# A change to a kernel

A Trainium2 kernel in Tile. Each change is traced through the code before it is run; then its result is given, and at the end why.

## The inputs

From the reference program:

~~~python
D_MODEL = 1024
BATCH = 1
SEQ = 256
DEPTH = 1
CHUNK = 64
D_POOL = D_MODEL // 2
POOL_WINDOWS = (2, 4, 8, 16)
POOL_GROUPS = len(POOL_WINDOWS)
POOL_GROUP_DIM = D_POOL // POOL_GROUPS
D_CONV = D_MODEL // 2
CONV_WIDTH = 3
D_IN = D_POOL + 3 * D_CONV + 2 * D_MODEL
N_KEYS = 128
N_EXPERTS = N_KEYS * N_KEYS
PEER_HEADS = 8
PEER_QUERY_DIM = 256
PEER_HALF = PEER_QUERY_DIM // 2
PEER_TOPK = 16
PEER_TOKEN_BLOCK = 128
RMS_EPS = 1e-6
DEPTH_2 = 2
N_A_LAYERS = DEPTH_2 // 2
N_B_LAYERS = DEPTH_2 - N_A_LAYERS
MEM_LEN = 256
MEM_HEADS = 4
MEM_HEAD_DIM = 64
MEM_W = MEM_HEADS * MEM_HEAD_DIM
MIX_W = D_MODEL
MAIN_W = MIX_W - MEM_W
GLA_HEADS = 4
GLA_DV = MAIN_W // GLA_HEADS
GLA_DK = GLA_DV // 2
GLA_RANK = 16
GLA_GATE_NORM = 16.0
GLA_CHUNK = 16
NSA_HEADS = 12
NSA_GROUPS = 4
NSA_HEAD_DIM = MAIN_W // NSA_HEADS
NSA_REP = NSA_HEADS // NSA_GROUPS
CMP_BLOCK = 32
CMP_STRIDE = 16
CMP_HIDDEN = 128
SEL_BLOCK = 64
SEL_TOPK = 16
WINDOW = 512
Q_BLOCK = 64
REL_BUCKETS = 32
def setup_inputs(seed=0):
    out = dict(first_inputs(seed))
    for name, value in second_inputs(seed + 1).items():
        if name != "x":
            out[name + "_2"] = value
    return out
def setup_inputs(seed=0):
    import zlib
    import numpy as np
    out = dict(_drawn_inputs(seed))
    spreads = {}
    factors = {'pool_scale': 3.101,
     'norm_mix_2': 5.157,
     'norm_mem_2': 8.0,
     'norm_ffn_2': 4.96,
     'conv_b_2': 8.0,
     'gla_b_gate_2': 8.0,
     'gla_out_norm_2': 8.0,
     'kv_norm_2': 8.0,
     'cmp_pos_2': 20.031,
     'cmp_b1_2': 200.0,
     'cmp_b2_2': 200.0,
     'final_norm_2': 22.917,
     'rel_bias_2': 3.903}
    for name, (base, spread) in spreads.items():
        noise = np.random.default_rng([zlib.crc32(name.encode()), seed]).standard_normal(out[name].shape)
        drawn = base * np.exp(spread * noise) if base else spread * noise
        out[name] = jnp.asarray(drawn.astype(out[name].dtype))
    for name, factor in factors.items():
        out[name] = (out[name] * factor).astype(out[name].dtype)
    return out
~~~

## The kernel

This version passes the check below. Parts that the changes do not touch are left out, as marked.

~~~python
import numpy as np
from contextlib import ExitStack
import concourse.bass as bass
import concourse.tile as tile
from concourse import mybir
from concourse.masks import make_identity
F32 = mybir.dt.float32
F32R = mybir.dt.float32r
U32 = mybir.dt.uint32
AF = mybir.ActivationFunctionType
OP = mybir.AluOpType
AX = mybir.AxisListType
PSUM = bass.MemoryType.PSUM
T = 256
# ... lines 15 to 117 left out
class Pair:
    def __init__(self, h, l):
        self.h, self.l = h, l
    def hi(self, i):
        return self.h[i // 4][:, i % 4]
    def lo(self, i):
        return self.l[i // 4][:, i % 4]
# ... lines 125 to 132 left out
class Flow:
# ... lines 134 to 137 left out
    def load(self, n):
        while len(self.raw) < min(n, len(self.srcs)):
            raw = self.k.wr.tile([128, 1024], F32, name="raw")
            src = self.srcs[len(self.raw)]
            self.k.nc.sync.dma_start(raw[:, :src.shape[-1]], src)
            self.raw.append(raw)
    def high(self, n):
        while len(self.hl) < min(n, len(self.srcs)):
            i = len(self.hl)
            self.load(i + 1)
            m = self.srcs[i].shape[-1]
            hi = self.k.wh.tile([128, 1024], F32R, name="whi", bufs=4)
            self.k.nc.scalar.activation(hi[:, :m], self.raw[i][:, :m], AF.Copy)
            self.hl.append([hi, None])
    def low(self, n):
        for i in range(max(self.c - 1, 0), min(n, len(self.srcs))):
            if self.hl[i] is not None and self.hl[i][1] is None:
                m = self.srcs[i].shape[-1]
                lo = self.k.wh.tile([128, 1024], F32R, name="wlo")
                self.k.nc.vector.tensor_sub(lo[:, :m], self.raw[i][:, :m], self.hl[i][0].bitcast(F32)[:, :m])
                self.hl[i][1] = lo
    def next(self):
        n = self.c
        self.c += 1
        self.load(n + 4)
        w = self.hl[n]
        self.hl[n] = None
        return w
    def finish(self):
        self.high(self.c + 2)
        self.low(self.c + 2)
        self.high(self.c + 3)
    def at(self, d, *fs):
        self.due.setdefault(self.t + d, []).extend(fs)
    def pe(self, d, *fs):
        self.mms.setdefault(self.t + d, []).extend(fs)
    def now(self, f):
        self.pe(-1, f)
    def late(self, d, *fs):
        self.end.setdefault(self.t + d, []).extend(fs)
    def beat(self):
        t = self.t
        self.t += 1
        for f in self.due.pop(t, []):
            f()
        for f in self.mms.setdefault(t, []):
            f()
        del self.mms[t]
    def rest(self):
        for f in self.end.pop(self.t - 1, []):
            f()
    def tick(self, unit=None, *then):
        if unit is not None:
            w = self.next()
            unit(*w)
        self.beat()
        if then:
            self.at(0, *then)
        if unit is not None:
            self.finish()
        self.rest()
    def halves(self, one, two, *then):
        w = self.next()
        one(*w)
        self.beat()
        two(*w)
        self.beat()
        if then:
            self.at(0, *then)
        self.finish()
        self.rest()
    def both(self, unit):
        w, v = self.next(), self.next()
        unit(w, v)
        self.beat()
        self.high(self.c + 1)
        self.low(self.c + 1)
        self.rest()
    def done(self):
        return self.c == len(self.srcs) and not self.due and not self.mms and not self.end
    def chain(self, d, *fs):
        for i, f in enumerate(fs):
            self.at(d + i, f)
class K:
    def __init__(self, ctx, tc, A, srcs):
        self.ctx, self.tc, self.nc, self.A = ctx, tc, tc.nc, A
        nc = self.nc
        self.const = ctx.enter_context(tc.tile_pool(name="const", bufs=1, side="left"))
        self.wr = ctx.enter_context(tc.tile_pool(name="wr", bufs=3, side="left"))
        self.wh = ctx.enter_context(tc.tile_pool(name="wh", bufs=3, side="left"))
        self.xop = ctx.enter_context(tc.tile_pool(name="xop", bufs=2, side="left"))
        self.ps = ctx.enter_context(tc.tile_pool(name="ps", bufs=4, space=PSUM))
        self.pa = ctx.enter_context(tc.tile_pool(name="pa", bufs=1, space=PSUM))
        c = self.const
        self.vecs = c.tile(list(A["vecs"].shape), F32, name="vecs")
        nc.scalar.dma_start(self.vecs, A["vecs"])
        self.ones = c.tile([128, 128], F32, name="ones")
        nc.vector.memset(self.ones, 1.0 / D)
        self.ident = c.tile([128, 128], F32, name="ident")
        make_identity(nc, self.ident)
# ... lines 238 to 246 stand in the diff
        return self.vecs[:, o + i:o + i + 1]
    def bank(self, shape):
        return self.ps.tile(shape, F32, name="bank")
    def accs(self, shape):
        return [self.pa.tile(shape, F32, name=f"acc{i}") for i in range(4)]
    def mm3(self, out, wh, wl, xh, xl, first, last, skip=False):
        mm = self.nc.tensor.matmul
        mm(out, wh, xh, start=first, stop=False, skip_group_check=skip)
        mm(out, wh, xl, start=False, stop=False, skip_group_check=skip)
        mm(out, wl, xh, start=False, stop=last, skip_group_check=skip)
    def unit(self, out, X, n=128, part=slice(0, 8), order=range(8)):
        def f(hi, lo):
            for i in range(8)[part]:
                kt = order[i]
                s = slice(kt * n, (kt + 1) * n)
                self.mm3(out, hi[:, s], lo[:, s], X.hi(kt), X.lo(kt), i == 0, i == 7)
        return f
    def linear(self, X, then, n=128, m=2, order=range(8)):
        ps = self.bank([128, 2, T])
        for i in range(m):
            self.flow.tick(self.unit(ps[0:n, i], X, n, order=order), *([lambda: then(ps)] if i == m - 1 else []))
    def halved(self, X, then, n=128, m=2):
        ps = self.bank([128, 2, T])
        for i in range(m):
            one, two = (self.unit(ps[0:n, i], X, n, slice(j, j + 4)) for j in (0, 4))
            self.flow.halves(one, two, *([lambda: then(ps)] if i == m - 1 else []))
    def token_major(self, accs, X, n, N, then):
        K2 = 1024 // n if n <= 512 else 1
        for i in range(8 // K2):
            def f(hi, lo, i=i):
                for kk in range(K2):
                    kt = K2 * i + kk
                    for a in range(2):
                        c = slice(a * 128, (a + 1) * 128)
                        for q in range(n // N):
                            s = slice(kk * n + q * N, kk * n + (q + 1) * N)
                            self.mm3(accs[a][q], X.hi(kt)[:, c], X.lo(kt)[:, c], hi[:, s], lo[:, s], kt == 0, kt == 7)
            self.flow.tick(f, *([then] if i == 8 // K2 - 1 else []))
    def split(self, h, l, x):
        self.nc.scalar.activation(h, x, AF.Copy)
        self.nc.vector.tensor_sub(l, x, h.bitcast(F32))
    def split_scaled(self, h, l, x, s):
        self.nc.scalar.activation(h, x, AF.Copy, scale=s)
        self.nc.vector.scalar_tensor_tensor(l, x, s, h.bitcast(F32), op0=OP.mult, op1=OP.subtract)
    def fold(self, sq):
        nc = self.nc
        nc.vector.tensor_add(sq[:, 0:4], sq[:, 0:4], sq[:, 4:8])
        nc.vector.tensor_add(sq[:, 0:2], sq[:, 0:2], sq[:, 2:4])
        nc.vector.tensor_add(sq[:, 0], sq[:, 0], sq[:, 1])
    def mean(self, sq):
        ps = self.bank([128, 2, T])
        self.nc.tensor.matmul(ps[:, 0], self.ones, sq, start=True, stop=True)
        return ps[:, 0]
    def rstd(self, out, ss, scale=1.0):
        self.nc.scalar.activation(out, ss, AF.Sqrt, bias=self.eps, scale=scale)
        self.nc.vector.reciprocal(out, out)
    def take_x(self):
        self.xs = ExitStack()
        self.xp = self.xs.enter_context(self.tc.tile_pool(name="xres", bufs=1, side="left"))
        self.sum = self.xp.tile([128, 2, T], F32, name="sum")
        self.r = self.xp.tile([128, T], F32, name="r")
        return self.xp.tile([128, 8, T], F32, name="x")
    def statistics(self, parts, r, rT=None, also=(), d=0):
        f, nc = self.flow, self.nc
        rT = self.rT if rT is None else rT
        def mean():
            ps = self.bank([128, 4, 128])
            for a in range(2):
                for i, s in enumerate(parts):
                    nc.tensor.matmul(ps[:, a, 0:1], s[:, a * 128:(a + 1) * 128], self.ones[:, 0:1], start=i == 0, stop=i == len(parts) - 1)
            f.at(0, lambda: rs(ps))
        def rs(ps):
            self.rstd(rT, ps[:, 0:2, 0])
            self.spread([(rT, r, *also)])
        f.pe(d, mean)
    def spread(self, sets, then=None):
        f, nc = self.flow, self.nc
        for i, (rT, *_) in enumerate(sets):
            for a in range(2):
                nc.vector.tensor_scalar(self.sum[:, 1 - i, a * 128:(a + 1) * 128], self.ident, rT[:, a:a + 1], float(D), op0=OP.mult, op1=OP.mult)
        def broadcast():
            ps = self.bank([128, 2, T])
            for i in range(len(sets)):
                nc.tensor.matmul(ps[:, i], self.ones, self.sum[:, 1 - i], start=True, stop=True)
            def out():
                for i, (_, r, *also) in enumerate(sets):
                    nc.scalar.activation(r, ps[:, i], AF.Copy)
                    for t, s in also:
                        nc.scalar.activation(t, ps[:, i], AF.Copy, scale=s)
                if then:
                    then()
            f.at(0, out)
        f.now(broadcast)
class Enter:
    def __init__(self, k, x, pool, X=None, gain=None, fold=True):
        self.k, self.x, self.X, self.gain, self.fold = k, x, X, gain, fold
        self.sq = [pool.tile([128, 2, T], F32, name=f"sq{i}") for i in range(2)]
    def gains(self, i):
        k = self.k
        for j in (2 * i, 2 * i + 1):
            k.nc.scalar.activation(self.X.hi(j), self.x[:, j], AF.Copy, scale=k.v(self.gain, j))
    def lows(self, i):
        k = self.k
        for j in (2 * i, 2 * i + 1):
            k.nc.vector.scalar_tensor_tensor(self.X.lo(j), self.x[:, j], k.v(self.gain, j), self.X.hi(j).bitcast(F32), op0=OP.mult, op1=OP.subtract)
    def square(self, i):
        k = self.k
        k.nc.scalar.activation(self.sq[i % 2] if i else k.sum, self.x[:, 2 * i:2 * i + 2], AF.Square)
    def add(self, i):
        k = self.k
        if 0 < i < 3 or (i == 3 and self.fold):
            k.nc.vector.tensor_add(k.sum, k.sum, self.sq[i % 2])
        if i == (3 if self.fold else 2):
            k.nc.vector.tensor_add(k.sum[:, 0], k.sum[:, 0], k.sum[:, 1])
    def parts(self):
        return [self.k.sum[:, 0], self.sq[1][:, 0], self.sq[1][:, 1]]
    def high(self, i):
        if self.X is not None:
            self.gains(i)
        self.square(i)
    def low(self, i):
        if self.X is not None:
            self.lows(i)
        self.add(i)
    def absorb(self, i, ps):
        self.k.nc.vector.tensor_add(self.x[:, 2 * i:2 * i + 2], self.x[:, 2 * i:2 * i + 2], ps)
    def piece(self, i, ps):
        self.absorb(i, ps)
        if i < 3:
            self.k.flow.at(0, lambda: self.high(i))
            self.k.flow.at(1, lambda: self.low(i))
        else:
            self.high(i)
            self.low(i)
    def project(self, Y, order=range(8)):
        for i in range(4):
            self.k.linear(Y, lambda ps, i=i: self.piece(i, ps), order=order)
def block1_sources(A):
    s = [A["w_in"][i] for i in range(32)]
    for i in range(4):
        s += [A["w_bp"][i], A["w_bc"][i]]
    return s + [A["w_out"][i] for i in range(8)]
def block1(k, x):
    tc, nc, A, flow = k.tc, k.nc, k.A, k.flow
    with ExitStack() as st:
        p = st.enter_context(tc.tile_pool(name="b1", bufs=1, side="right"))
        w = st.enter_context(tc.tile_pool(name="b1w", bufs=2, side="right"))
        X = operand(k.xop)
        M = operand(p, 2, "m", 4)
        sq = p.tile([128, 8, T], F32, name="sq")
        gw = p.tile([128, 4, 128], F32, name="gw")
# ... lines 398 to 406 stand in the diff
        zp = p.tile([128, 4, 16 + T], F32, name="zp")
        up = p.tile([128, 4, 2 + T], F32, name="up")
        nc.gpsimd.memset(zp[:, :, 0:16], 0.0)
        nc.gpsimd.memset(up[:, :, 0:2], 0.0)
        e = Enter(k, x, p, fold=False)
# ... lines 412 to 437 stand in the diff
        ph = operand(p, 1, "ph", 2)
        add = nc.vector.tensor_add
        flow.at(1, lambda: add(s1[:, 0:4, 1:], zp[:, :, 1:], zp[:, :, :-1]))
        flow.at(2, lambda: add(s2[:, 1:4, 3:], s1[:, 1:4, 3:], s1[:, 1:4, 1:-2]))
        flow.at(3, lambda: (add(s1[:, 2:4, 7:], s2[:, 2:4, 7:], s2[:, 2:4, 3:-4]),
                            nc.vector.tensor_mul(pt[:, 0], s1[:, 0, W0:], ic[:, 0])))
        flow.at(4, lambda: (add(s2[:, 3:4, 15:], s1[:, 3:4, 15:], s1[:, 3:4, 7:-8]),
                            nc.vector.tensor_mul(pt[:, 1], s2[:, 1, W0:], ic[:, 1]),
                            nc.vector.tensor_mul(pt[:, 2], s1[:, 2, W0:], ic[:, 2])))
        flow.at(5, lambda: (nc.vector.tensor_mul(pt[:, 3], s2[:, 3, W0:], ic[:, 3]),
                            nc.vector.tensor_sub(pt, pt, zp[:, :, W0:])))
        def groups(i):
            ps = k.bank([128, 2, T])
            for j in range(2):
                nc.tensor.matmul(ps[:, j], gw[:, i + j], pt[:, i + j], start=True, stop=True)
            def out():
                for j in range(2):
                    k.split_scaled(ph.hi(i + j), ph.lo(i + j), ps[:, j], k.v("pool_scale", i + j))
            flow.at(0, out)
        flow.pe(6, lambda: groups(0))
        flow.pe(7, lambda: groups(2))
        def conv_in(i):
            return lambda ps: nc.vector.tensor_mul(up[:, i:i + 2, 2:], ps, rb)
        for i in (0, 2):
            k.linear(X, conv_in(i))
        cy = p.tile([128, 4, T], F32, name="cy")
        def conv(g):
            nc.scalar.activation(cy[:, g], up[:, g, 0:T], AF.Copy, scale=k.v("conv0", g))
            def taps():
                for t in (1, 2):
                    nc.vector.scalar_tensor_tensor(cy[:, g], up[:, g, t:T + t], k.v(f"conv{t}", g), cy[:, g], op0=OP.mult, op1=OP.add)
            flow.at(0, taps)
        def gate_in(i):
            def f(ps):
                t = w.tile([128, 2, T], F32, name="tv")
                nc.vector.tensor_mul(t, ps, rb)
                u = up[:, i:i + 2, 2:]
                nc.vector.tensor_mul(u, u, t)
                flow.at(0, lambda: conv(i))
                flow.at(1, lambda: conv(i + 1))
            return f
        for i in (0, 2):
            k.linear(X, gate_in(i))
        ch = operand(p, 1, "ch", 2)
        def conv_out(i):
            def f(ps):
                t = w.tile([128, 2, T], F32, name="tv")
                nc.vector.tensor_mul(t, ps, rb)
                s = slice(i, i + 2)
                flow.at(3, lambda: nc.vector.tensor_mul(cy[:, s], cy[:, s], t))
                flow.at(4, lambda: k.split(ch.hi2(i), ch.lo2(i), cy[:, s]))
            return f
        for i in (0, 2):
            k.linear(X, conv_out(i))
        ga = p.tile([128, 8, T], F32, name="ga")
        gb = p.tile([128, 8, T], F32, name="gb")
        def sig(g, i):
            def f(ps):
                s = slice(i, i + 2)
                nc.vector.tensor_mul(g[:, s], ps, rb)
                flow.at(0, lambda: nc.scalar.activation(g[:, s], g[:, s], AF.Sigmoid))
            return f
        for g in (ga, gb):
            for i in range(0, 8, 2):
                k.linear(X, sig(g, i))
        flow.tick()
        def branch(i, o, g, last):
            s = slice(2 * i, 2 * i + 2)
            ps = k.bank([128, 2, T])
            def f(hi, lo):
                hi = hi.rearrange("p (k n) -> p k n", k=4)
                lo = lo.rearrange("p (k n) -> p k n", k=4)
                for j in range(2):
                    for kt in range(4):
                        n = slice(j * 128, j * 128 + 128)
                        k.mm3(ps[:, j], hi[:, kt, n], lo[:, kt, n], o.hi(kt), o.lo(kt), kt == 0, kt == 3)
            def then():
                nc.vector.tensor_mul(g[:, s], g[:, s], ps)
                if last:
                    nc.vector.tensor_add(ga[:, s], ga[:, s], gb[:, s])
# ... lines 518 to 532 left out
        flow.high(flow.c + 3)
        flow.tick()
        flow.low(flow.c + 3)
# ... lines 536 to 544 left out
def peer(k, x, acc):
    tc, nc, A = k.tc, k.nc, k.A
    S = k.flow
    with ExitStack() as st:
# ... lines 549 to 559 left out
        X = operand(k.xop)
# ... lines 561 to 563 left out
        for j in range(8):
            if j < 7:
                scaled(j + 1)
            k.split(X.hi(j), X.lo(j), tmp[:, 1, j])
# ... lines 568 to 589 left out
        def keys(h):
# ... lines 591 to 595 left out
            def first(p):
                return lambda: top16([(v[:, a, p], ix[:, a, p], sc[:, a, 2 * h + p]) for a in range(2)])
# ... lines 598 to 618 left out
            side.append((2.1, first(0)))
            side.append((2.1, first(1)))
            side.append((4.1, pairs))
            side.append((4.0, lookup))
        def weigh():
# ... lines 624 to 629 left out
            def two():
# ... lines 631 to 633 left out
                ps = [k.bank([128, 4, 128]) for _ in range(2)]
                def turn_():
                    for a in range(2):
                        for i, t in enumerate((sel[:, a, 0], sel[:, a, 1], g[:, 8 * a:8 * a + 8])):
                            nc.tensor.transpose(ps[a][:, i], t.rearrange("p a b -> p (a b)"), k.ident)
                def out():
                    for a in range(2):
                        ta = slice(a * 128, (a + 1) * 128)
# ... lines 642 to 650 left out
        def gate(t0):
# ... lines 652 to 665 left out
            ps = k.bank([128, GT, 128])
# ... lines 667 to 669 left out
            def apply():
# ... lines 671 to 681 left out
                for a, g in rest:
                    nc.scalar.activation(a, g, AF.Copy)
# ... lines 684 to 722 left out
        ps = None
        prev = None
        for i in range(16):
            if i % 2 == 0:
                ps = k.bank([128, 2, T])
            if i == 0:
                continue
            def unit(*w, ps=ps):
                n = len(w) // 2
                for kt in range(8):
                    s = slice(kt * 128, (kt + 1) * 128)
                    for j in range(n):
                        k.mm3(ps[:, (i + 1 - n + j) % 2], w[2 * j][:, s], w[2 * j + 1][:, s], X.hi(kt), X.lo(kt), kt == 0 and j == 0, kt == 7, skip=n > 1)
            def evac(i=i, ps=ps):
                nc.scalar.activation(q[:, i - 1:i + 1], ps, AF.Copy)
                h = i // 2
                def scores():
                    pb = k.bank([128, 2, 2, 128])
# ... lines 741 to 744 left out
                    def out():
                        nc.scalar.activation(sc[:, :, 2 * h:2 * h + 2], pb, AF.Copy)
# ... lines 747 to 752 left out
        for i in range(128):
            if i % 2 == 0:
                ps = k.bank([128, 2, T])
            def unit(hi, lo, out=ps[:, i % 2]):
                for kt in range(8):
                    s = slice(kt * 128, (kt + 1) * 128)
                    k.mm3(out, hi[:, s], lo[:, s], X.hi(kt), X.lo(kt), kt == 0, kt == 7)
# ... lines 760 to 790 left out
        def expand(js, ws):
            for n in range(8):
                s = slice(n * 128, (n + 1) * 128)
                for i, (hi, lo) in zip(js, ws):
                    w = W[i // 4 * 4]
                    k.mm3(acc[n // 2][:, n % 2], hi[:, s], lo[:, s], w.hi(i % 4), w.lo(i % 4), False, i == 127, skip=True)
        for i in range(127):
            if i % 4 == 1 and i + 3 < 128:
                S.at(0, lambda i=i: split(i + 3))
            if i == 36:
                mt = pA.tile([128, 8192], F32, name="A")
                part = lambda n: mt[:, n * 2048:(n + 1) * 2048].rearrange("p (a t) -> p a t", a=8)
                S.at(0, lambda: mem.load(part(0)))
            if 44 <= i < 48:
                S.at(0, lambda i=i: mem.square(part(1), i - 44))
            if i == 52:
                S.at(0, lambda: mem.stat(part(1)))
# ... lines 808 to 811 left out
            if i < 126:
                S.tick(lambda hi, lo: expand([i], [(hi, lo)]))
        S.both(lambda *ws: expand([126, 127], ws))
        S.finish()
        la = PrepA(k, acc, part(2), part(3))
        mem.keys(0, M)
        mem.values(0, M)
        la.first()
# ... lines 820 to 822 left out
class Mem:
    def __init__(self, k, pool):
        self.k = k
        self.r = pool.tile([128, T], F32, name="memr")
        self.rT = pool.tile([128, 2], F32, name="memrT")
        self.kT = [pool.tile([128, 2, T], F32, name=f"kT{i}") for i in range(2)]
        self.v = [pool.tile([128, 2, T], F32, name=f"mv{i}") for i in range(2)]
    def load(self, x):
        self.x = x
        self.k.nc.gpsimd.dma_start(x, self.k.A["memT"])
    def square(self, sq, i):
        self.k.nc.scalar.activation(sq[:, 2 * i:2 * i + 2], self.x[:, 2 * i:2 * i + 2], AF.Square)
    def stat(self, sq):
        self.k.fold(sq)
        self.k.statistics([sq[:, 0]], self.r, rT=self.rT)
# ... lines 838 to 841 left out
    def split(self, i, M, j):
        self.k.split_scaled(M.hi(j), M.lo(j), self.x[:, j], self.k.v(f"norm_mem_2{i}", j))
    def keys(self, i, M):
        k = self.k
        k.linear(M, lambda ps: k.nc.vector.tensor_mul(self.kT[i], ps, bc(self.r, 2)))
    def values(self, i, M):
        k = self.k
        ps = k.bank([128, 2, T])
        for b in range(2):
            def f(hi, lo, b=b):
                for kt in range(4):
                    s = slice(kt * 256, (kt + 1) * 256)
                    for m in range(2):
                        c = slice(m * 128, (m + 1) * 128)
                        kk = 4 * b + kt
                        k.mm3(ps[:, m], M.hi(kk)[:, c], M.lo(kk)[:, c], hi[:, s], lo[:, s], kk == 0 and m == 0, kk == 7, skip=True)
            k.flow.tick(f)
        def out():
            for m in range(2):
                k.nc.scalar.activation(self.v[i][:, m], ps[:, m], AF.Copy, scale=self.rT[:, m:m + 1])
        k.flow.at(0, out)
class MemAttend:
    def __init__(self, k, p, mq, mem, i, put, tag):
# ... lines 865 to 870 left out
        for j in range(2):
            c = slice(64 * j, 64 * j + 64)
# ... lines 873 to 876 left out
    def start(self, ds):
        for i, d in enumerate(ds):
            self.k.flow.pe(d, lambda i=i: self.group(i // 2, i % 2))
    def group(self, a, b):
        k, nc, flow = self.k, self.k.nc, self.k.flow
        ta = slice(a * 128, (a + 1) * 128)
        i = 2 * a + b
        ps = k.bank([128, 2, T])
# ... lines 885 to 899 left out
        def turns():
            pt = k.bank([128, 2, 2, 128])
# ... lines 902 to 904 left out
            def out():
                nc.scalar.activation(pT, pt, AF.Copy)
                flow.now(product)
            flow.at(0, out)
        def product():
            o = k.bank([128, 512])[:, 0:128]
# ... lines 911 to 915 left out
def turn(k, X, main, i):
    nc = k.nc
    ps = k.bank([128, 2, T])
# ... lines 919 to 932 left out
class PrepA:
    def __init__(self, k, acc, sq, tmp):
        nc, flow = k.nc, k.flow
# ... lines 936 to 941 left out
        self.X = operand(k.xop)
        def take(js):
            for j in js:
                k.split_scaled(self.X.hi(j), self.X.lo(j), self.at(j), gg[:, j:j + 1])
# ... lines 946 to 957 left out
        flow.late(0, lambda: take(range(4, 8)))
        flow.late(1, squares)
        flow.late(2, weighted)
        flow.late(3, lambda: k.fold(sq))
# ... lines 962 to 964 left out
    def means(self):
        k = self.k
        self.ps = k.bank([128, 4, 128])
        for i, s in enumerate((self.sq[:, 0], self.s2[:, 0])):
            for a in range(2):
                k.nc.tensor.matmul(self.ps[:, 2 * i + a, 0:1], s[:, a * 128:(a + 1) * 128], k.ones[:, 0:1], start=True, stop=True)
    def first(self):
        k = self.k
        self.q01 = k.bank([128, 2, T])
        k.flow.tick(k.unit(self.q01[0:112, 0], self.X, 112))
        k.flow.tick(k.unit(self.q01[0:96, 1], self.X, 96))
        self.q23 = k.bank([128, 2, T])
        k.flow.tick(k.unit(self.q23[0:96, 0], self.X, 96))
def layer_a(k, x, mem, prep):
    tc, nc, A, flow = k.tc, k.nc, k.A, k.flow
    X = prep.X
    with ExitStack() as st:
        p = st.enter_context(tc.tile_pool(name="la", bufs=1, side="right"))
        r1, r, rq = (p.tile([128, T], F32, name=n) for n in ("r1", "r", "rq"))
        r1T, r2T, rT = (p.tile([128, 2], F32, name=n) for n in ("r1T", "r2T", "rT"))
# ... lines 985 to 1005 left out
        def norms():
# ... lines 1007 to 1010 left out
            nc.vector.tensor_mul(rT, r1T, r2T)
            k.spread([(rT, r, (rq, 96 ** -0.5)), (r1T, r1)], scaled)
# ... lines 1013 to 1020 left out
        flow.at(4, lambda: mem.load(work))
# ... lines 1022 to 1025 left out
        def logits():
            ps = [k.bank([128, 2, T]) for i in range(2)]
# ... lines 1028 to 1060 left out
        def gram(l, a):
            ps = k.bank([128, 4, 128])
            lh, rh = (kk, q) if l < 0 else (E[l], E[l])
            ta = slice(a * 128, (a + 1) * 128)
            tb = slice(0, 128) if l == 7 else ta
            for h in range(4):
                nc.tensor.matmul(ps[:, h], lh[0:96, h, tb], rh[0:96, h, ta], start=True, stop=True)
            def out():
                if l == 7:
                    nc.scalar.activation(S[2], ps, AF.Copy)
                elif l >= 5:
                    L = 1 << l
                    for b in range(0, 128, 2 * L):
                        nc.scalar.activation(S[a][b:b + L, :, b + L:b + 2 * L], ps[b:b + L, :, b + L:b + 2 * L], AF.Copy)
# ... lines 1075 to 1081 left out
        def outputs(a):
            pss = [k.bank([128, 512]) for b in range(2)]
            o = [pss[h // 2][:, (h % 2) * 192:(h % 2 + 1) * 192] for h in range(4)]
            for h in range(4):
                c = slice(h * 192, (h + 1) * 192)
# ... lines 1087 to 1102 left out
        for l, d in enumerate(LV):
            flow.at(d, lambda l=l: level(l))
        for l, d in enumerate(LQ):
            flow.at(d, lambda l=l: times_q(l))
        for l, d in enumerate(LK):
            flow.at(d, lambda l=l: times_k(l))
        for l, d in enumerate(LG):
            for a, t in enumerate(d):
                flow.pe(t, lambda l=l - 1, a=a + (l == 8): gram(l, a))
        flow.tick(k.unit(prep.q23[0:96, 1], X, 96), lambda: heads(q, rq, 2)(prep.q23))
        k.linear(X, heads(kk, r, 0), 96)
        k.linear(X, heads(kk, r, 2), 96)
        def tokens(t, func, then=None):
            acc = k.accs([128, 512])
            acc = [[acc[2 * a + b][:, 0:384] for b in range(2)] for a in range(2)]
            def out():
                for a in range(2):
                    for b in range(2):
                        nc.scalar.activation(t[:, a, b * 384:(b + 1) * 384], acc[a][b], func, scale=rT[:, a:a + 1])
# ... lines 1122 to 1125 left out
        ma = MemAttend(k, p, mq, mem, 0, lambda b, ta, o: nc.scalar.activation(mo[:, b, ta], o, AF.Copy), "kv")
        k.linear(X, lambda ps: nc.vector.tensor_mul(mq, ps, bc(r, 2)))
        ma.start(LM)
        tokens(v, AF.Copy)
# ... lines 1130 to 1146 left out
        X = operand(k.xop)
# ... lines 1148 to 1158 left out
def ffn(k, x, X, li, out=None, extra=None):
    tc, nc, A, flow = k.tc, k.nc, k.A, k.flow
    with ExitStack() as st:
        p = st.enter_context(tc.tile_pool(name="ff", bufs=1, side="right"))
        w = st.enter_context(tc.tile_pool(name="ffw", bufs=3, side="right"))
        rb = bc(k.r, 2)
# ... lines 1165 to 1183 left out
        def up(j):
            def product(ps):
# ... lines 1186 to 1189 left out
                else:
                    nc.vector.tensor_mul(u[:, :, 2:], ps, rb)
                c = w.tile([128, 2, T], F32, name="c")
                def first():
                    for b in range(2):
                        i = 22 * b + j
                        nc.scalar.activation(c[:, b], u[:, b, 0:T], AF.Identity, bias=k.v(f"conv_b_2{li}", i), scale=k.v(f"conv_w_2{li}0", i))
# ... lines 1197 to 1206 left out
                if j < 20:
                    flow.chain(0, first, taps, gate, cut)
                elif j == 20:
                    flow.chain(0, first, taps, lambda: (gate(), cut()))
                else:
                    first()
                    flow.low(flow.c + 3)
                    flow.high(flow.c + 4)
                    for s in (taps, gate, cut):
                        s()
                    flow.late(0, lambda: nc.scalar.activation(junk, k.eps, AF.Sqrt))
            k.linear(X, product if j < 21 else lambda ps: flow.late(-1, lambda: product(ps)))
        def down(js, ws):
            if out is None:
                for n in range(8):
                    s = slice(n * 128, (n + 1) * 128)
                    for j, (hi, lo) in zip(js, ws):
                        k.mm3(acc[n // 2][:, n % 2], hi[:, s], lo[:, s], *F[j], j == 0 and n % 2 == 0, j == 21, skip=True)
                return
            for a in range(2):
                c = slice(a * 128, (a + 1) * 128)
                for j, (hi, lo) in zip(js, ws):
                    for b in range(2):
                        s = slice(b * 512, (b + 1) * 512)
                        k.mm3(accb[a][b], F[j][0][:, c], F[j][1][:, c], hi[:, s], lo[:, s], False, j == 21, skip=True)
        for j in range(23):
            if j < 22:
                up(j)
            if j >= 3:
                flow.tick(lambda hi, lo: down([j - 3], [(hi, lo)]))
        if out is None:
            for j in (20, 21):
                flow.tick(lambda hi, lo: down([j], [(hi, lo)]))
            return acc
        flow.both(lambda *ws: down([20, 21], ws))
# ... lines 1242 to 1265 left out
class Static:
# ... lines 1267 to 1292 left out
    def table(self):
        k, nc = self.k, self.k.nc
        ps = k.bank([128, 512])
        nc.tensor.matmul(ps[0:12, 0:384], self.tb, self.ce[:, 0:384], start=True, stop=True)
        def out():
            nc.scalar.activation(self.F, ps[0:12, 0:384], AF.Copy)
# ... lines 1299 to 1302 left out
    def flips(self, i):
        k, nc = self.k, self.k.nc
        ps = k.bank([128, 2, T])
        for j in range(2):
            nc.tensor.matmul(ps[:, j], self.flip, self.hk[:, 2 * i + j], start=True, stop=True)
        k.flow.at(0, lambda: nc.scalar.activation(self.bias[:, 2 * i:2 * i + 2], ps, AF.Copy))
    def coarse(self):
        k, nc = self.k, self.k.nc
        ps = k.bank([128, 512])
        for m in range(4):
            s = slice(384 + m * 128, 384 + (m + 1) * 128)
            nc.tensor.matmul(ps[:, m * 12:(m + 1) * 12], self.ce[:, s], self.tb, start=True, stop=True)
        def out():
            nc.scalar.activation(self.G, ps[:, 0:48].rearrange("p (m h) -> p m h", m=4), AF.Copy)
# ... lines 1317 to 1324 left out
def layer_b(k, x, acc, mem, sta):
    tc, nc, A, flow = k.tc, k.nc, k.A, k.flow
    with ExitStack() as st:
        p = st.enter_context(tc.tile_pool(name="lb", bufs=1, side="right"))
        X = operand(k.xop)
# ... lines 1330 to 1332 left out
        rT = p.tile([128, 2], F32, name="rT")
        rb = bc(r, 2)
        for i in range(4):
            en.absorb(i, acc[i])
            en.gains(i)
            if i == 2:
                flow.high(flow.c + 3)
# ... lines 1340 to 1342 left out
        flow.low(flow.c + 3)
# ... lines 1344 to 1347 left out
        flow.late(0, sums)
        k.statistics([k.sum[:, 0]], r, rT, [(rq, 0.125)], d=1)
        for j in range(8):
            flow.late(1 + j // 2, lambda j=j: k.split_scaled(Z.hi(j), Z.lo(j), x[:, j], k.v("norm_mix_21", j)))
# ... lines 1352 to 1379 left out
        def compress(i):
# ... lines 1381 to 1384 left out
            def position():
                src = pr.rearrange("p g (n c s) -> p c g n s", c=8, s=2)
                for j in range(2):
                    c = slice(8 * j, 8 * j + 8)
                    blk = src[:, :, :, 14 + j::-1, 0] if j == 0 else src[:, :, :, 15:0:-1, 0]
                    nc.vector.tensor_tensor(fl[:, c, :, 0:15], blk, cp[i][:, c, None, None].to_broadcast([128, 8, 4, 15]), op=OP.add)
                flow.pe(0, first)
            hv = hd[:, i, :, 0:16]
            def first():
                ps = k.bank([128, 512])
                for c in range(16):
                    nc.tensor.matmul(ps[:, 0:64], w1[i][:, c], fl[:, c].rearrange("p g n -> p (g n)"), start=c == 0, stop=c == 15)
                def hidden():
                    nc.vector.tensor_scalar(hv, ps[:, 0:64].rearrange("p (g n) -> p g n", g=4), k.v(f"cmp_b1_2{i}", 0), None, op0=OP.add)
                    nc.scalar.activation(he, hv, AF.Exp, scale=-1.0)
                def gate():
                    nc.vector.tensor_scalar(he, he, 1.0, None, op0=OP.add)
                    nc.vector.reciprocal(he, he)
                    nc.vector.tensor_mul(hv, hv, he)
                    flow.now(second)
                flow.chain(0, hidden, gate)
            def second():
                ps = k.bank([128, 512])
                hf = hd[:, i].rearrange("p g n -> p (g n)")
                if i == 0:
                    nc.tensor.matmul(ps[:, 0:128], w2k, hf, start=True, stop=True)
                    def out():
                        for u in range(2):
                            c = slice(64 * u, 64 * u + 64)
# ... lines 1414 to 1416 left out
                else:
                    nc.tensor.matmul(ps[:, 0:64], hf, w2v, start=True, stop=True)
                    def out():
                        for g in range(4):
                            s = slice(32 * g, 32 * g + 32)
# ... lines 1422 to 1425 left out
            def f(ps):
                nc.vector.tensor_mul(t, ps, bc(s, 2))
                if then:
                    then()
# ... lines 1430 to 1441 left out
        def keys(t):
            def f(ps):
                for u in range(2):
                    c = slice(64 * u, 64 * u + 64)
                    nc.vector.tensor_mul(t[c, :, u], ps[c], bc(r[c], 2))
            return f
        def values():
            for a in range(2):
                for br in range(2):
                    for u in range(2):
                        v = av[a][:, br * 256:(br + 1) * 256].rearrange("p (g d) -> p g d", g=4)[:, u::2]
                        nc.scalar.activation(vp[br][:, a, u::2, 64 * u:64 * u + 64], v, AF.Copy, scale=rT[:, a:a + 1])
# ... lines 1454 to 1468 left out
        def group(a, br, i):
            n = 128 * (a + 1)
            ta = slice(a * 128, (a + 1) * 128)
            vi, rr = i // 3, i % 3
            ps = k.bank([128, 2, n])
# ... lines 1474 to 1491 left out
            def turns():
                pt = k.bank([128, 2, n])
                for u in range(2):
                    for m in range(a + 1):
                        cc = slice(m * 128, (m + 1) * 128)
                        nc.tensor.transpose(pt[:, u, cc], scv[:, u, cc], k.ident)
                def out():
                    pT = p.tile([128, 512], F32, name="pT", bufs=2)
                    pv = pT[:, 0:2 * n].rearrange("p (h n) -> p h n", h=2)
                    nc.scalar.activation(pv, pt, AF.Copy)
# ... lines 1502 to 1509 left out
        def compressed(a):
            ta = slice(a * 128, (a + 1) * 128)
            ps = k.bank([128, 6, 2, 32])
# ... lines 1513 to 1518 left out
            def add():
                for vi in range(2):
                    s = slice(2 * vi, 2 * vi + 2)
# ... lines 1522 to 1533 left out
            def turns():
                pt = k.bank([128, 4, 128])
                for rr in range(3):
                    nc.tensor.transpose(pt[:, rr], pc[:, rr].rearrange("p g n -> p (g n)"), k.ident)
                def out():
                    nc.scalar.activation(pT, pt[:, 0:3], AF.Copy)
# ... lines 1540 to 1547 left out
        def gates(ps):
            nc.scalar.activation(gs, ps[0:36, 0], AF.Copy)
            flow.now(gates_turn)
        def gates_turn():
            ps = k.bank([128, 2, T])
            for a in range(2):
                nc.tensor.transpose(ps[:, a, 0:36], gs[:, a * 128:(a + 1) * 128], k.ident[0:36, 0:36])
            def ex():
                for a in range(2):
                    nc.vector.tensor_scalar(gt[:, a], ps[:, a, 0:36], rT[:, a:a + 1], None, op0=OP.mult)
# ... lines 1558 to 1565 left out
        ps = k.bank([128, 2, T])
        def selected(*ws):
            for kt in range(8):
                s = slice(kt * 128, (kt + 1) * 128)
                for j, (hi, lo) in enumerate(ws):
                    k.mm3(ps[:, j], hi[:, s], lo[:, s], X.hi(kt), X.lo(kt), kt + j == 0, kt == 7, skip=True)
        flow.late(3, lambda: keys(kb[0])(ps))
        flow.both(selected)
        av = [k.pa.tile([128, 512], F32, name=f"acc{2 + i}") for i in range(2)]
        k.token_major([[av[0]], [av[1]]], X, 512, 512, values)
        k.linear(Z, gates, 36, 1)
        k.linear(Z, lambda ps: nc.vector.tensor_mul(q[:, 0:2], ps, bc(rq, 2)))
# ... lines 1578 to 1582 left out
        ma = MemAttend(k, p, mq, mem, 1, lambda b, ta, o: k.split(Y().hi(6 + b)[:, ta], Y().lo(6 + b)[:, ta], o), "mkv")
        ma.start(MEMB)
        for br, ds in ((1, SEL), (2, WIN)):
            for i, d in enumerate(ds):
# ... lines 1587 to 1589 left out
        for n in UNITS:
# ... lines 1591 to 1593 left out
            elif n[0] == "c":
                i = int(n[1])
                k.halved(X, lambda ps, i=i: (nc.vector.tensor_mul(kc2[i], ps, rb), compress(i)))
            elif n == "kw":
                k.halved(X, keys(kb[1]))
            else:
                k.halved(Z, lambda ps: nc.vector.tensor_mul(mq, ps, rb))
        for i in range(LASTB - 24):
            flow.tick()
        X = operand(k.xop)
# ... lines 1604 to 1636 left out
~~~

## The check

Each version is built for the chip and then run in the instruction-level simulator with its race detector on. The run must end, and the outputs must be finite and agree with the reference within bounds. A version can fail by a data race, a semaphore race, a deadlock, NaN or inf, wrong values, a read of memory that it has not written, or a refusal by the build. The simulator fills memory that was never written with NaN and refuses most reads of bytes that still belong to an earlier tile. Tile gives a tile its slot at its first write; tiles of one tag take their slots in the order in which the code first writes them, while other ready work may be reordered; a deadlock over slots is found when the kernel is built.

## Change 1, to the kernel above

~~~diff
--- before.py
+++ after.py
@@ -238,9 +238,10 @@
         self.iota = c.tile([128, 128], F32, name="iota")
         nc.gpsimd.iota(self.iota, pattern=[[1, 128]], base=0, channel_multiplier=0,
                        allow_small_or_imprecise_dtypes=True)
+        self.rT = c.tile([128, 2], F32, name="rT")
         self.eps = c.tile([128, 1], F32, name="eps")
         nc.vector.memset(self.eps, 1e-6)
-        self.rT = c.tile([128, 2], F32, name="rT")
+        nc.scalar.activation(self.rT[:, 0:1], self.eps, AF.Copy)
         self.flow = Flow(self, srcs)
     def v(self, name, i):
         o, n = VECS[name]
@@ -398,9 +399,8 @@
         ic = p.tile([128, 4, T], F32, name="ic")
         for i in range(4):
             nc.sync.dma_start(x[:, 2 * i:2 * i + 2], A["xT"][:, 2 * i:2 * i + 2])
-            if i == 0:
-                flow.load(1)
-        flow.load(2)
+            if i < 2:
+                flow.load(i + 1)
         flow.load(3)
         nc.sync.dma_start(gw.rearrange("p a b -> p (a b)"), A["pool_gw"])
         nc.sync.dma_start(ic.rearrange("p a b -> p (a b)"), A["icnt"].to_broadcast([128, 1024]))
@@ -412,26 +412,30 @@
         for i in range(4):
             for j in (2 * i, 2 * i + 1):
                 k.split_scaled(X.hi(j), X.lo(j), x[:, j], k.v("g_mix", j))
-            if i == 0:
-                flow.high(1)
-                flow.low(1)
-            if i == 2:
-                flow.high(2)
-        flow.low(2)
+            if i < 2:
+                flow.high(i + 1)
+                flow.low(i + 1)
+        flow.high(3)
+        flow.low(3)
         for i in range(4):
             nc.scalar.activation(sq[:, 2 * i:2 * i + 2], x[:, 2 * i:2 * i + 2], AF.Square)
-        flow.high(3)
         k.fold(sq)
         r = p.tile([128, T], F32, name="r")
         k.statistics([sq[:, 0]], r, d=1)
         rb = bc(r, 2)
         W0 = 16
-        def zpool(i):
-            def f(ps):
-                nc.vector.tensor_mul(zp[:, i:i + 2, W0:], ps, rb)
-            return f if i else lambda ps: flow.late(0, lambda: f(ps))
-        for i in (0, 2):
-            k.linear(X, zpool(i))
+        def zpool(i, ps):
+            nc.vector.tensor_mul(zp[:, i:i + 2, W0:], ps, rb)
+        ps = k.bank([128, 2, T])
+        def first(*ws):
+            for part in (range(4), range(4, 8)):
+                for j, (hi, lo) in enumerate(ws):
+                    for kt in part:
+                        s = slice(kt * 128, (kt + 1) * 128)
+                        k.mm3(ps[:, j], hi[:, s], lo[:, s], X.hi(kt), X.lo(kt), kt + j == 0, kt == 7, skip=True)
+        flow.late(3, lambda: zpool(0, ps))
+        flow.both(first)
+        k.linear(X, lambda ps: flow.late(0, lambda: zpool(2, ps)))
         s1 = p.tile([128, 4, W0 + T], F32, name="s1")
         s2 = p.tile([128, 4, W0 + T], F32, name="s2")
         pt = p.tile([128, 4, T], F32, name="pt")
~~~

### Trace

1. The diff, hunk by hunk.
- K.__init__: `rT` is allocated before `eps`, and `nc.scalar.activation(self.rT[:, 0:1], self.eps, AF.Copy)` is added (const pool, SBUF, ScalarE).
- block1 loads: `flow.load(1)` follows x piece 0, `flow.load(2)` follows x piece 1, then `flow.load(3)` (tag `raw`, 3 slots).
- block1 splits: high/low of weights 0, 1 and 2 all come before the beats (tags `whi`, 4 slots, and `wlo`, 3 slots).
- zpool: the first pair runs through `flow.both(first)` on one `bank` tile, evacuated by `flow.late(3, ...)`. The second pair is a `linear` whose evacuation goes through `flow.late(0, ...)`. Both write `zp`.

2. Does the added activation read written bytes? `nc.vector.memset(self.eps, 1e-6)` stands directly above it. The operand is [128,1] fp32 in SBUF and so is the output, which is legal for ScalarE. Later `rstd(rT, ps[:, 0:2, 0])` writes both columns of `rT` before any use as a scalar. Column 1 is not read here. Both tiles come from a bufs=1 pool under separate names, and the sizes are unchanged.

3. Can the loads stall on `raw` slots? Raw 0, 1 and 2 fill the three slots. `both` calls `next()` twice: n=0 gives load(4), so raw 3 takes raw 0's slot; n=1 gives load(5), so raw 4 takes raw 1's slot. The readers of raw 0 and 1 are hi0, lo0, hi1 and lo1, all issued in the split loop. None of them waits on a later load. The following tick has n=2 and load(6): raw 5 takes raw 2's slot, whose readers hi2 and lo2 come from `flow.high(3)` and `flow.low(3)`. No cycle.

4. Can `whi` or `wlo` stall? Before the beats hi0..2 hold three of four slots and lo0..2 hold three of three. After `both`, c=2: `high(3)` finds nothing to do, and `low(3)` loops over 1..2, where hl[1] is None and hl[2] already has its low. The first linear tick takes n=2, then `finish` with c=3 makes hi3, hi4, lo3, lo4 and hi5. Hi4 takes hi0's slot, hi5 takes hi1's, lo3 and lo4 take lo0's and lo1's. Their last readers are the matmuls of `first`, already issued. A later trip, n=4: load(8) puts raw 7 in raw 4's slot, whose hi4 and lo4 exist by then. The slots hold up.

5. Are the PSUM flags of `first` right? The tile [128,2,256] fp32 is 2048 bytes, one bank. The order is j=0 kt 0..3, j=1 kt 0..3, j=0 kt 4..7, j=1 kt 4..7. `kt + j == 0` is true only for j=0, kt=0, and `mm3` puts start on its first matmul only. By the Trainium skill's PSUM page, start clears the bits of the whole bank in the written quadrants; the first matmul of j=1 therefore meets clear bits in its own 256 columns and overwrites, then adds. The two groups use disjoint columns, which that page requires. Stop on j=0, kt=7 has no effect on bits. Each output is 256 columns, within a bank.

6. Is the right `ps` captured? `zpool(0, ps)` reads block1's `ps` late. The `ps` of `groups`, `branch` and the lambdas are locals of their own, and no other block1-level rebinding is printed before the call fires. The bank stays the first one.

7. Now the beats. Let t be 0 when `flow.late(3, ...)` is called; only differences matter. That puts zpool(0) in end[3]. `both`: beat 0, t becomes 1, rest pops end[0]. The linear for the second pair: tick one runs beat 1 (t=2), tick two runs beat 2 (t=3). After beat 2, `self.at(0, *then)` appends the `then` callback to due[3].

8. When is `r` ready? `statistics(..., d=1)` was called at t=0, so `mean` is in mms[1]. In beat 1 it files `rs` in due[2]. In beat 2 `rs` calls `spread`, whose `f.now(broadcast)` is pe(-1) with self.t=3, mms[2], run in that same beat; it files `out` in due[3]. So `out` precedes the `then` callback of step 7 in due[3], and `r` is written before either zpool.

9. When does zpool(2) write `zp[:, 2:4, 16:]`, and when is it first read? After the linear, t=3, with no tick before `flow.at(1, lambda: add(s1[:, 0:4, 1:], zp[:, :, 1:], zp[:, :, :-1]))`. That add therefore goes to due[4].
- First conv_in tick: `beat` sets self.t to 4 and then runs due[3]. The `then` callback calls `flow.late(0, ...)`, and `late` uses `self.t + d`, so zpool(2) lands in end[4], not end[3]. `rest` pops end[self.t - 1] = end[3]: zpool(0) is issued.
- Second conv_in tick: `beat` takes t=4 and runs due[4], the s1 add over all four groups. Only afterwards does `rest` pop end[4] and issue zpool(2).

10. Does anything write `zp[:, 2:4, 16:]` earlier? The printed writers of `zp` are the gpsimd memset of columns 0:16 and the two zpool calls; zpool(0) covers groups 0:2. So the add reads groups 2 and 3, columns 16..271, before their writer exists in program order.

11. Could dependency tracking repair this? Tile takes the order from the code: the add becomes an earlier reader and zpool(2) a later writer, which must wait for it. So the accesses are ordered, but the wrong way round; no race arises. In the old code the loop ended at t=4, zpool(2) ran directly in due[4], and the add was in due[5], which closes the same question there.

12. What does the read return? Block1 opens the `b1` pool and no earlier write to those bytes is printed; they are unwritten and hold the simulator's NaN fill. The sums s1 for groups 2 and 3 take it, and `pt` follows.

13. Weighing: slots, flags, `r` and the new activation close. The premature read of `zp` groups 2 and 3 occurs on every schedule and early in the run. The forecast is a failure as a read of memory never written, at the first s1 add. The same fault may be reported as NaN on the way, which ranks second.

Verdict before the run: it reads memory that it has not written, or goes out of bounds (chance of passing: 4 in 100).

### Result

The version read memory that it had not written, or went out of bounds.

~~~text
RuntimeError: Attempt to read data for sbuf tensor zp_125 (id: 29) accessed memory that's partially uninitialized
~~~

## Trying a fix

Step 9 found this fault. The message's `zp_125` (id 29) is `zp`, whose groups 2 and 3 the first s1 add reads in due[4], before end[4] issues `zpool(2)`. That evacuation must be issued by end[3], beside `zpool(0)`, whose own offset is right.

~~~diff
--- before.py
+++ after.py
@@ -436,5 +436,5 @@
         flow.late(3, lambda: zpool(0, ps))
         flow.both(first)
-        k.linear(X, lambda ps: flow.late(0, lambda: zpool(2, ps)))
+        k.linear(X, lambda ps: flow.late(-1, lambda: zpool(2, ps)))
         s1 = p.tile([128, 4, W0 + T], F32, name="s1")
         s2 = p.tile([128, 4, W0 + T], F32, name="s2")
~~~

The callback runs with `self.t` at 4, so `late(-1)` files into end[3], which the same tick's `rest` pops. Both zpool writes then precede the add in due[4] and follow `out`, which writes `r` in due[3]. No tile is added, and the second pair's bank is released one beat earlier. The first conv_in bank can take the slot that `mean` used. A fault later in the run could still have been hidden, which is the main remaining risk. Chance of passing: 91 in 100.

The patched version passed the check.

The run confirms that the patch cures the fault: `zpool(2)` still comes after that tick's `finish`, deferred by one beat less than in the change, and nothing else of the change is given up. "must be issued by end[3]" holds only while the add stays in due[4]; filing the add and its chain a beat later was open too. The changed loads, splits and activation passed only together, and the patched version was not run on a chip.

## Why change 1 failed

The rule comes from the code's counters: `beat` raises `self.t` before it runs what is due, and `rest` runs after it, so a deferred write must land in an end list popped before the reader's beat. Before the change, the second pair's evacuation was called directly in its callback, a beat ahead of the add.

The output on a chip would be wrong too (inferred, not run): Tile tracks dependencies in traced order, so the later write waits for the add, which uses leftover bytes.

The trace in hindsight. The forecast of a failure was right, and by the true cause; step 9 decided it. That `out` runs in due[3], as step 8 finds, is also what lets the patched version multiply by a written `r`: `rest` pops end[3] only after that beat.

The result settles how the fault shows: the simulator refuses the read at once, so the NaN that step 12 follows into `s1` and `pt`, and that step 13 ranked second, is not what is reported. Step 10 rests on the printed writers of `zp`, and both runs agree with it. The patched version keeps the loads, splits and flags of steps 3 to 5, and its pass agrees with what they concluded.

To carry over. When a change removes a tick or defers a write by `late` in such a beat queue, recount the counter at each filing and check that every writer still comes before its first reader; `late(0)` called from a due callback runs only in the `rest` that follows the next beat, while a reader filed for that next beat runs before that `rest`.
